# A change to a kernel

A Trainium2 kernel in Tile for eight cores. Each change is traced through the code before it is run; then its result is given, and at the end why.

## The inputs

From the reference program:

~~~python
D_MODEL = 1024
BATCH = 1
SEQ = 1024
DEPTH = 1
MIX_WIDTH = D_MODEL
ATT_WIDTH = MIX_WIDTH // 2
GMLP_WIDTH = MIX_WIDTH - ATT_WIDTH
ATT_HEAD_DIM = 64
N_ATT_HEADS = ATT_WIDTH // ATT_HEAD_DIM
N_GMLP_GROUPS = 8
GMLP_GROUP_DIM = GMLP_WIDTH // N_GMLP_GROUPS
CHUNK = 128
Q_BLOCK = 128
D_FF = 2816
CONV_WIDTH = 3
EPS = 1e-6
Q_END = ATT_WIDTH
K_END = 2 * ATT_WIDTH
V_END = 3 * ATT_WIDTH
U_END = V_END + GMLP_WIDTH
G_END = U_END + GMLP_WIDTH
IN_COLS = G_END + N_ATT_HEADS
kernel_name = "fox_gmlp_convffn_hybrid"
_drawn_inputs = setup_float32
def setup_float32(seed: int = 0) -> dict:
    key = jax.random.key(0)
    ks = jax.random.split(key, 16)
    f32 = jnp.float32
    x = jax.random.normal(ks[0], (BATCH, SEQ, D_MODEL), f32)
    norm_mix_g = 1.0 + 0.02 * jax.random.normal(ks[1], (DEPTH, D_MODEL), f32)
    w_in = jax.random.normal(ks[2], (DEPTH, D_MODEL, IN_COLS), f32) * D_MODEL ** -0.5
    b_forget = 2.0 + 0.5 * jax.random.normal(ks[3], (DEPTH, N_ATT_HEADS), f32)
    gmlp_norm_g = 1.0 + 0.02 * jax.random.normal(ks[4], (DEPTH, GMLP_WIDTH), f32)
    w_spatial = jax.random.normal(ks[5], (DEPTH, N_GMLP_GROUPS, CHUNK, CHUNK), f32) * CHUNK ** -0.5
    b_spatial = 1.0 + 0.1 * jax.random.normal(ks[6], (DEPTH, N_GMLP_GROUPS, CHUNK), f32)
    w_out = jax.random.normal(ks[7], (DEPTH, MIX_WIDTH, D_MODEL), f32) * MIX_WIDTH ** -0.5
    norm_ffn_g = 1.0 + 0.02 * jax.random.normal(ks[8], (DEPTH, D_MODEL), f32)
    w_up = jax.random.normal(ks[9], (DEPTH, D_MODEL, 2 * D_FF), f32) * D_MODEL ** -0.5
    conv_w = jax.random.normal(ks[10], (DEPTH, CONV_WIDTH, 2 * D_FF), f32) * CONV_WIDTH ** -0.5
    conv_b = 0.01 * jax.random.normal(ks[11], (DEPTH, 2 * D_FF), f32)
    w_down = jax.random.normal(ks[12], (DEPTH, D_FF, D_MODEL), f32) * D_FF ** -0.5
    norm_final_g = 1.0 + 0.02 * jax.random.normal(ks[13], (D_MODEL,), f32)
    return {"x": x, "norm_mix_g": norm_mix_g, "w_in": w_in, "b_forget": b_forget,
            "gmlp_norm_g": gmlp_norm_g, "w_spatial": w_spatial, "b_spatial": b_spatial,
            "w_out": w_out, "norm_ffn_g": norm_ffn_g, "w_up": w_up, "conv_w": conv_w,
            "conv_b": conv_b, "w_down": w_down, "norm_final_g": norm_final_g}
def setup_float32(seed=0):
    import zlib
    import numpy as np
    out = dict(_drawn_inputs(seed))
    spreads = {}
    factors = {'norm_mix_g': 3.543,
     'gmlp_norm_g': 8.0,
     'norm_ffn_g': 4.552,
     'conv_b': 22.153,
     'norm_final_g': 7.537}
    for name, (base, spread) in spreads.items():
        noise = np.random.default_rng([zlib.crc32(name.encode()), seed]).standard_normal(out[name].shape)
        drawn = base * np.exp(spread * noise) if base else spread * noise
        out[name] = __import__('jax').numpy.asarray(drawn.astype(out[name].dtype))
    for name, factor in factors.items():
        out[name] = (out[name] * factor).astype(out[name].dtype)
    return out
def setup_inputs():
    return {k: jnp.asarray(v).astype(jnp.bfloat16) for k, v in setup_float32(0).items()}
~~~

## The kernel

This version passes the check below.

~~~python
import concourse.bass as bass
from concourse import mybir
from concourse.libnrt import PhysicalAddress
from concourse.replica_groups import get_dma_mask_from_physical, logical_to_physical_core_id
from concourse.kernels.custom_comms.mesh import tile_mesh_allgather_device, tile_mesh_alltoall_device
AF = mybir.ActivationFunctionType
ALU = mybir.AluOpType
AX = mybir.AxisListType
BF = mybir.dt.bfloat16
F32 = mybir.dt.float32
G8 = [list(range(8))]
EPS = 1e-6
NEG = -1.0e30
def input_shard_spec():
    eight = ("core_a", "core_b", "hbm")
    return {
        "w_spatial": (None, eight, None, None),
        "b_spatial": (None, eight, None),
        "gmlp_norm_g": (None, eight),
        "b_forget": (None, eight),
    }
def kernel(tc, ins, outs):
    nc = tc.nc
    out = outs[0][0]
    x = ins["x"][0]
    w_in = ins["w_in"][0]
    w_out = ins["w_out"][0]
    w_up = ins["w_up"][0]
    w_down = ins["w_down"][0]
    with tc.sbuf_pool(name="sb", bufs=1) as sb, tc.sbuf_pool(name="wk", bufs=2) as wk, tc.psum_pool(
        name="pp", bufs=8
    ) as pp:
        TAGS = {"ps": 5, "nat": 2, "po": 1}
        def ps(dt=F32, shape=(128, 512), tag="ps"):
            return pp.tile(list(shape), dt, tag=tag, name=tag, bufs=TAGS[tag])
        identf = sb.tile([128, 128], F32, name="identf")
        ident = sb.tile([128, 128], BF, name="ident")
        triu = sb.tile([128, 128], F32, name="triu")
        onesf = sb.tile([128, 128], F32, name="onesf")
        onesb = sb.tile([1, 128], BF, name="onesb")
        maskq = sb.tile([128, 128], BF, name="maskq")
        pairs = sb.tile([128, 128], F32, name="pairs")
        epst = sb.tile([128, 1], F32, name="epst")
        zb = sb.tile([128, 512], BF, name="zb")
        w_in_sb = sb.tile([128, 8, 321], BF, name="w_in_sb", tag="early0")
        w_out_sb = sb.tile([128, 8, 1024], BF, name="w_out_sb")
        w_up_sb = sb.tile([128, 8, 704], BF, name="w_up_sb")
        w_dn_sb = [sb.tile([128, 3, 1024], BF, name=f"wd{r}") for r in range(6)] + [None, None]
        xt = sb.tile([128, 4, 1024], BF, name="xt", tag="early1")
        xr = [sb.tile([128, 512], BF, name=f"xr{h}") for h in range(2)]
        rows = sb.tile([17, 128], BF, name="rows")
        prow = sb.tile([1, 1024 + 65], BF, name="prow")
        cw = sb.tile([4, 704], BF, name="cw")
        wsp = sb.tile([128, 128], BF, name="wsp")
        gate = sb.tile([1, 8], BF, name="gate")
        nc.scalar.preload_act_table_set("natural_log_exp_and_others")
        nc.sync.dma_start(out=xt[:, 0, :], in_=x[0:128, :])
        nc.sync.dma_start(out=xt[:, 1, :], in_=x[128:256, :])
        nc.sync.dma_start(out=rows[0:8, :], in_=ins["norm_mix_g"][0].rearrange("(t p) -> t p", p=128))
        nc.sync.dma_start(out=xt[:, 2, :], in_=x[256:384, :])
        nc.sync.dma_start(out=rows[8:16, :], in_=ins["norm_ffn_g"][0].rearrange("(t p) -> t p", p=128))
        nc.sync.dma_start(out=rows[16:17, :], in_=ins["b_spatial"][0])
        nc.sync.dma_start(out=xt[:, 3, :], in_=x[384:512, :])
        pid = nc.sync.partition_id()
        nc.vector.memset(zb[:], 0.0)
        nc.vector.memset(identf[:], 0.0)
        nc.vector.memset(onesf[:], 1.0)
        nc.vector.memset(onesb[:], 1.0)
        nc.vector.memset(epst[:], EPS)
        nc.gpsimd.affine_select(out=identf[:], in_=identf[:], compare_op=ALU.not_equal, fill=1.0, base=0,
                                pattern=[[-1, 128]], channel_multiplier=1)
        nc.vector.tensor_copy(ident[:], identf[:])
        nc.gpsimd.affine_select(out=maskq[:], in_=zb[:, 0:128], compare_op=ALU.is_ge, fill=NEG, base=0,
                                pattern=[[-1, 128]], channel_multiplier=1)
        nc.gpsimd.affine_select(out=triu[:], in_=onesf[:], compare_op=ALU.is_ge, fill=0.0, base=0,
                                pattern=[[1, 128]], channel_multiplier=-1)
        nc.vector.tensor_copy(pairs[:], identf[:])
        nc.vector.tensor_copy(pairs[0:64, 64:128], identf[0:64, 0:64])
        nc.vector.tensor_copy(pairs[64:128, 0:64], identf[64:128, 64:128])
        def load_xr(h):
            for c in range(2):
                nc.sync.dma_start(out=xr[h][c * 64:(c + 1) * 64, :],
                                  in_=x[bass.ds(pid * 64 + h * 512, 64), c * 512:(c + 1) * 512])
        w_in_v = w_in.rearrange("(t p) c -> p t c", p=128)
        def load_w_in():
            nc.sync.dma_start(out=w_in_sb[:, :, 320:321], in_=w_in_v[:, :, bass.ds(pid + 2560, 1)])
            for dst, src in ((128, 1536), (192, 2048), (256, 1024), (0, 0), (64, 512)):
                nc.sync.dma_start(out=w_in_sb[:, :, dst:dst + 64], in_=w_in_v[:, :, bass.ds(pid * 64 + src, 64)])
        nc.gpsimd.dma_start(out=prow[:, 0:64], in_=ins["gmlp_norm_g"][:, :])
        nc.gpsimd.dma_start(out=prow[:, 64:65], in_=ins["b_forget"][:, :])
        nc.gpsimd.dma_start(out=wsp[:], in_=ins["w_spatial"][0, 0])
        nc.gpsimd.dma_start(out=prow[:, 65:65 + 1024], in_=ins["norm_final_g"][:].unsqueeze(0))
        def load_cw():
            for a in range(2):
                nc.sync.dma_start(out=cw[0:3, a * 352:(a + 1) * 352],
                                  in_=ins["conv_w"][0][:, bass.ds(pid * 352 + a * 2816, 352)])
                nc.sync.dma_start(out=cw[3:4, a * 352:(a + 1) * 352],
                                  in_=ins["conv_b"][0:1, bass.ds(pid * 352 + a * 2816, 352)])
        def load_w_out():
            for r in range(0, 8, 4):
                for a in range(2):
                    w_o = w_out[a * 512 + r * 64:a * 512 + r * 64 + 256, :].rearrange("(r p) n -> p r n", p=64)
                    nc.sync.dma_start(out=w_out_sb[a * 64:(a + 1) * 64, r:r + 4], in_=w_o)
        def load_w_up():
            w_up_v = w_up.rearrange("(t p) c -> p t c", p=128)
            for a in range(2):
                nc.sync.dma_start(out=w_up_sb[:, :, a * 352:(a + 1) * 352],
                                  in_=w_up_v[:, :, bass.ds(pid * 352 + a * 2816, 352)])
        def load_w_dn(r0, r1):
            for r in range(r0, r1):
                if r >= 6:
                    w_dn_sb[r] = sb.tile([128, 3, 1024], BF, name=f"wd{r}", tag=f"early{r - 6}")
                nc.sync.dma_start(out=w_dn_sb[r][:, 0:2, :],
                                  in_=w_down[r * 352:r * 352 + 256, :].rearrange("(t p) n -> p t n", p=128))
                nc.sync.dma_start(out=w_dn_sb[r][0:96, 2, :], in_=w_down[r * 352 + 256:r * 352 + 352, :])
        def hold(i, ap):
            nc.sync.dma_start(out=gate[:, i:i + 1], in_=ap)
        par = sb.tile([128, 17], F32, name="par")
        bc65 = sb.tile([128, 65], F32, name="bc65")
        wsT = sb.tile([128, 128], BF, name="wsT")
        def params0():
            p0 = ps()
            nc.tensor.matmul(p0[:, 0:17], lhsT=rows[:], rhs=ident[0:17, 0:17], start=True, stop=True)
            nc.vector.tensor_copy(par[:], p0[:, 0:17])
        def params1():
            p1 = ps()
            nc.tensor.matmul(p1[:, 0:65], lhsT=onesb[:], rhs=prow[:, 0:65], start=True, stop=True)
            nc.vector.tensor_copy(bc65[:], p1[:, 0:65])
            p2 = ps(BF, (128, 1024))
            nc.tensor.transpose(p2[:, 0:128], wsp[:], ident[:])
            nc.vector.tensor_tensor(wsT[:], p2[:, 0:128], triu[:], ALU.mult)
        qa = sb.tile([66, 1024], BF, name="qa")
        ka = sb.tile([66, 1024], BF, name="ka")
        vaug = sb.tile([128, 8, 65], BF, name="vaug")
        uv = sb.tile([128, 8, 128], BF, name="uv")
        z = sb.tile([128, 8], F32, name="z")
        nlf = sb.tile([128, 8], F32, name="nlf")
        pref = sb.tile([128, 9], F32, name="pref")
        chl = sb.tile([128, 8, 2], BF, name="chl")
        mixN = [sb.tile([128, 4, 128], BF, name=f"mixN{h}") for h in range(2)]
        mixT = [sb.tile([128, 512], BF, name=f"mixT{h}") for h in range(2)]
        mixr = [sb.tile([128, 8, 64], BF, name=f"mixr{h}") for h in range(2)]
        h2 = [sb.tile([128, 512], F32, name=f"h2_{h}") for h in range(2)]
        hs0 = [sb.tile([128, 512], BF, name=f"hs0_{h}") for h in range(2)]
        hs = [sb.tile([128, 512], BF, name=f"hsend{h}") for h in range(2)]
        xT = [sb.tile([128, 8, 512], BF, name=f"xT{h}", tag=f"xT{h}") for h in range(2)]
        hr = [sb.tile([128, 8, 512], BF, name=f"hrecv{h}") for h in range(2)]
        hc = sb.tile([128, 6, 2 + 1024], BF, name="hc")
        acts = [sb.tile([128, 3, 512], BF, name=f"acts{h}") for h in range(2)]
        actr = [sb.tile([128, 8, 3, 64], BF, name=f"actr{h}") for h in range(2)]
        osend = [sb.tile([128, 512], BF, name=f"os{h}") for h in range(2)]
        cwT = sb.tile([128, 6, 4], F32, name="cwT")
        gfin = sb.tile([128, 512], F32, name="gfin")
        def fills():
            nc.vector.memset(pref[:, 0:1], 0.0)
            nc.gpsimd.memset(qa[64:66, :], 1.0)
            nc.gpsimd.memset(vaug[:, :, 64:65], 1.0)
            nc.gpsimd.memset(hc[:, :, 0:2], 0.0)
            for h in range(2):
                nc.gpsimd.memset(acts[h][96:128, 2, :], 0.0)
        def rsqrt_mean(dst, src, dim):
            nc.scalar.activation(dst, src, AF.Ln, scale=1.0 / dim, bias=epst[:])
            nc.scalar.activation(dst, dst, AF.Exp, scale=-0.5)
        def sumsq(src):
            junk = wk.tile([128, 512], BF, name="junk2", tag="junk2")
            s1 = wk.tile([128, 1], F32, name="s1", tag="s1")
            nc.scalar.activation(junk[:], src, AF.Square, accum_out=s1[:])
            return s1
        def row_rstd(s1, pr=None):
            p = ps()
            nc.tensor.matmul(p[:, 0:1], lhsT=(pairs if pr is None else pr)[:], rhs=s1[:], start=True, stop=True)
            s3 = wk.tile([128, 1], F32, name="s3", tag="s3")
            rsqrt_mean(s3[:], p[:, 0:1], 1024.0)
            return s3
        nts = {}
        def nt_hn(key, src, s3):
            nts[key] = wk.tile([128, 512], BF, name="hn", tag="hn")
            nc.vector.tensor_scalar(nts[key][:], src, s3[:], None, ALU.mult)
        def nt_tr(key):
            tp = ps(BF, (128, 4, 2, 64))
            for d in range(4):
                nc.tensor.transpose(tp[:, d], nts[key][:, d * 128:(d + 1) * 128], ident[:])
            nts[key] = tp
        def nt_ev(key, gain, dst):
            nc.vector.tensor_tensor(dst.rearrange("p (c d f) -> p d c f", c=2, d=4), nts[key][:],
                                    gain.rearrange("p (c d) -> p d c", c=2).unsqueeze(3).to_broadcast(
                                        [128, 4, 2, 64]), ALU.mult)
        def gather(dst, src):
            tile_mesh_allgather_device(tc, dst, src, "R p f -> S p R f", replica_groups=G8)
        xs = {}
        def x_sq(t):
            junk = wk.tile([128, 1024], BF, name="junk4", tag="junk4", bufs=1)
            s1 = wk.tile([128, 1], F32, name="s1x", tag="s1x", bufs=4)
            s3 = wk.tile([128, 1], F32, name="s3x", tag="s3x", bufs=4)
            nc.scalar.activation(junk[:], xt[:, t, :], AF.Square, accum_out=s1[:])
            rsqrt_mean(s3[:], s1[:], 1024.0)
            xs[t] = s3
        def x_hn(t):
            hn = wk.tile([128, 1024], BF, name="hn4", tag="pt", bufs=3)
            nc.vector.tensor_scalar(hn[:], xt[:, t, :], xs[t][:], None, ALU.mult)
            xs[t] = hn
        def x_tr(t):
            tp = ps(BF, (128, 8, 128))
            for k in range(8):
                nc.tensor.transpose(tp[:, k], xs[t][:, k * 128:(k + 1) * 128], ident[:])
            xs[t] = tp
        def x_ev(t):
            nc.vector.tensor_tensor(xT[0][:, :, t * 128:(t + 1) * 128], xs[t][:],
                                    par[:, 0:8].unsqueeze(2).to_broadcast([128, 8, 128]), ALU.mult)
        def stage0_send(h):
            nt_ev("x", par[:, 0:8], hs0[h][:])
            tile_mesh_allgather_device(tc, xT[h][:].rearrange("p k (r f) -> p k r f", r=8),
                                       hs0[h][:].rearrange("p (k f) -> p k f", k=8), "R p k f -> S p k R f",
                                       replica_groups=G8)
        def warm(n, src):
            p = ps()
            for i in range(n):
                nc.tensor.matmul(p[:], lhsT=ident[:], rhs=src, start=(i == 0), stop=(i == n - 1))
        pns = {}
        def nat(h, t):
            if t % 2 == 0:
                pns[h, t // 2] = ps(F32, (128, 2, 193), "nat")
            pn = pns[h, t // 2]
            for kt in range(8):
                nc.tensor.matmul(pn[:, t % 2, :], lhsT=xT[h][:, kt, t * 128:(t + 1) * 128],
                                 rhs=w_in_sb[:, kt, 128:321], start=(kt == 0), stop=(kt == 7))
        def zadd(h, tt):
            T = 4 * h + 2 * tt
            nc.vector.tensor_scalar(z[:, T:T + 2], pns[h, tt][:, :, 192], bc65[:, 64:65], None, ALU.add)
        def vcopy(h):
            for tt in range(2):
                T = 4 * h + 2 * tt
                nc.vector.tensor_copy(vaug[:, T:T + 2, 0:64], pns[h, tt][:, :, 128:192])
        def gelu(h, tt):
            T = 4 * h + 2 * tt
            nc.scalar.activation(uv[:, T:T + 2, :], pns[h, tt][:, :, 0:128], AF.Gelu_apprx_tanh)
        def qk(h, k0, k1):
            if k0 == 0:
                pns[h, "q"] = ps()
            for kt in range(k0, k1):
                nc.tensor.matmul(pns[h, "q"][:], lhsT=w_in_sb[:, kt, 0:128], rhs=xT[h][:, kt, :],
                                 start=(kt == 0), stop=(kt == 7))
        def qk_out(h):
            cols = slice(h * 512, h * 512 + 512)
            pq = pns[h, "q"]
            nc.scalar.mul(qa[0:64, cols], pq[0:64, :], 0.125)
            nc.scalar.copy(ka[0:64, cols], pq[64:128, :])
        def forget1(h):
            t4 = slice(4 * h, 4 * h + 4)
            ab = wk.tile([128, 4], F32, name="ab", tag="ab")
            ex = wk.tile([128, 4], F32, name="ex", tag="ex")
            ln = wk.tile([128, 4], F32, name="ln", tag="ln")
            mn = wk.tile([128, 4], F32, name="mn", tag="mn")
            nc.vector.tensor_scalar(mn[:], z[:, t4], 0.0, None, ALU.min)
            nc.vector.scalar_tensor_tensor(ab[:], mn[:], 2.0, z[:, t4], ALU.mult, ALU.subtract)
            nc.scalar.activation(ex[:], ab[:], AF.Exp)
            nc.scalar.activation(ln[:], ex[:], AF.Ln, bias=1.0)
            pns[h, "f"] = (ln, mn)
        def forget2(h):
            t4 = slice(4 * h, 4 * h + 4)
            ln, mn = pns[h, "f"]
            nc.vector.tensor_tensor(nlf[:, t4], ln[:], mn[:], ALU.subtract)
            nc.vector.tensor_tensor_scan(pref[:, 4 * h + 1:4 * h + 5], onesf[:, 0:4], nlf[:, t4],
                                         pref[:, 4 * h:4 * h + 1], ALU.mult, ALU.add)
            pc = ps()
            nc.tensor.matmul(pc[:, 0:4], lhsT=triu[:], rhs=nlf[:, t4], start=True, stop=False)
            nc.tensor.matmul(pc[:, 0:4], lhsT=onesf[:], rhs=pref[:, t4], start=False, stop=True)
            nc.vector.tensor_copy(chl[:, t4, 0], pc[:, 0:4])
            nc.vector.tensor_tensor(chl[:, t4, 1], pc[:, 0:4], chl[:, t4, 0], ALU.subtract)
        def crow(h):
            pr = ps()
            for t in range(4):
                nc.tensor.matmul(pr[64:66, t * 128:(t + 1) * 128], lhsT=chl[:, 4 * h + t, :], rhs=ident[:],
                                 start=True, stop=True)
            nc.vector.tensor_copy(ka[64:66, h * 512:h * 512 + 512], pr[64:66, :])
        vns = [None, None]
        def gmlp1a_v(h):
            t4 = slice(4 * h, 4 * h + 4)
            sq = wk.tile([128, 4, 64], F32, name="sq", tag="sq")
            nc.vector.tensor_tensor(sq[:], uv[:, t4, 64:128], uv[:, t4, 64:128], ALU.mult)
            sg_ss = wk.tile([128, 4], F32, name="sg_ss", tag="sg_ss")
            nc.vector.reduce_sum(sg_ss[:], sq[:], axis=AX.X)
            pns[h, "ss"] = sg_ss
            vg = wk.tile([128, 4, 64], F32, name="vg", tag="vg")
            nc.vector.tensor_tensor(vg[:], uv[:, t4, 64:128], bc65[:, 0:64].unsqueeze(1).to_broadcast([128, 4, 64]),
                                    ALU.mult)
            pns[h, "vg"] = vg
        def gmlp1a_s(h):
            rs = wk.tile([128, 4], F32, name="sg_rs", tag="sg_rs")
            rsqrt_mean(rs[:], pns[h, "ss"][:], 64.0)
            pns[h, "rs"] = rs
        def gmlp1b(h):
            vns[h] = wk.tile([128, 4, 64], BF, name="vn", tag="vn")
            nc.vector.tensor_tensor(vns[h][:], pns[h, "vg"][:],
                                    pns[h, "rs"][:].unsqueeze(2).to_broadcast([128, 4, 64]), ALU.mult)
        def gmlp2(h):
            t4 = slice(4 * h, 4 * h + 4)
            pm = ps(F32, (128, 4, 64))
            nc.tensor.matmul(pm[:], lhsT=wsT[:], rhs=vns[h][:], start=True, stop=True)
            nc.vector.scalar_tensor_tensor(mixN[h][:, :, 64:128], pm[:], par[:, 16:17], uv[:, t4, 0:64], ALU.add,
                                           ALU.mult)
        pts, ptTs, pos = {}, {}, [None, None]
        def att_s(h, i):
            T = 4 * h + i
            parts = []
            for c in range(h + 1):
                w = 512 if c < h else (i + 1) * 128
                p = ps()
                nc.tensor.matmul(p[:, 0:w], lhsT=qa[:, T * 128:T * 128 + 128], rhs=ka[:, c * 512:c * 512 + w],
                                 start=True, stop=(c < h))
                if c == h:
                    nc.tensor.matmul(p[:, w - 128:w], lhsT=ident[:], rhs=maskq[:], start=False, stop=True)
                parts.append((p, c, w))
            pts[h, i] = parts
        def att_m(h, i):
            mx = wk.tile([128, 2], F32, name="mx", tag="mx", bufs=4)
            for p, c, w in pts[h, i]:
                nc.vector.reduce_max(mx[:, c:c + 1], p[:, 0:w], axis=AX.X, negate=True)
            if h:
                nc.vector.tensor_tensor(mx[:, 0:1], mx[:, 0:1], mx[:, 1:2], ALU.min)
            pts[h, i, "m"] = mx
        def att_e(h, i):
            pt = wk.tile([128, 1024], BF, name="pt", tag="pt", bufs=3)
            for p, c, w in pts[h, i]:
                nc.scalar.activation(pt[:, c * 512:c * 512 + w], p[:, 0:w], AF.Exp, bias=pts[h, i, "m"][:, 0:1])
            pts[h, i] = pt
        def att_t(h, i):
            n = 4 * h + i + 1
            tp = ps(BF, (128, 1024))
            for j in range(n):
                nc.tensor.transpose(tp[:, j * 128:(j + 1) * 128], pts[h, i][:, j * 128:(j + 1) * 128], ident[:])
            pts[h, i] = tp
        def att_c(h, i):
            n = 4 * h + i + 1
            pT = wk.tile([128, 1024], BF, name="ptT", tag="ptT", bufs=3)
            nc.vector.tensor_copy(pT[:, 0:n * 128], pts[h, i][:, 0:n * 128])
            ptTs[h, i] = pT
        def att_v(h, i):
            n = 4 * h + i + 1
            if i == 0:
                pos[h] = ps(F32, (128, 4, 65), "po")
            for j in range(n):
                nc.tensor.matmul(pos[h][:, i, :], lhsT=ptTs[h, i][:, j * 128:(j + 1) * 128], rhs=vaug[:, j, :],
                                 start=(j == 0), stop=(j == n - 1))
        def finish_mix(h):
            rec = wk.tile([128, 4], F32, name="rec", tag="rec")
            nc.vector.reciprocal(rec[:], pos[h][:, :, 64])
            nc.vector.tensor_tensor(mixN[h][:, :, 0:64], pos[h][:, :, 0:64],
                                    rec[:].unsqueeze(2).to_broadcast([128, 4, 64]), ALU.mult)
            tp = ps(BF, (128, 4, 128))
            for t in range(4):
                nc.tensor.transpose(tp[:, t, :], mixN[h][:, t, :], ident[:])
            nc.vector.tensor_copy(mixT[h][:].rearrange("p (a b) -> p a b", a=4), tp[:])
        def exchange1(h):
            tile_mesh_alltoall_device(tc, mixr[h][:], mixT[h][:].rearrange("p (s f) -> p s f", s=8),
                                      "R p S f -> S p R f", replica_groups=G8)
        s1s, s3s = [None, None], [None, None]
        def stage3_mm(h):
            p = ps()
            for r in range(8):
                for c in range(2):
                    nc.tensor.matmul(p[c * 64:(c + 1) * 64, :], lhsT=mixr[h][:, r, :],
                                     rhs=w_out_sb[:, r, c * 512:(c + 1) * 512], start=(r == 0), stop=(r == 7))
            s1s[h] = p
        def stage3_add(h):
            nc.vector.tensor_tensor(h2[h][:], s1s[h][:], xr[h][:], ALU.add)
            s1s[h] = sumsq(h2[h][:])
        def stage3_rs(h):
            s3s[h] = row_rstd(s1s[h])
        def stage3_hn(h):
            nt_hn(h, h2[h][:], s3s[h])
        def stage3_send(h):
            nt_ev(h, par[:, 8:16], hs[h][:])
            gather(hr[h][:], hs[h][:])
        def conv_params():
            pw = ps()
            for ct in range(6):
                n = 96 if ct % 3 == 2 else 128
                c0 = (ct // 3) * 352 + (ct % 3) * 128
                nc.tensor.matmul(pw[0:n, ct * 4:ct * 4 + 4], lhsT=cw[:, c0:c0 + n], rhs=ident[0:4, 0:4], start=True,
                                 stop=True)
            for a in range(2):
                nc.vector.tensor_copy(cwT[:, a * 3:a * 3 + 2, :].rearrange("p a b -> p (a b)"),
                                      pw[:, a * 12:a * 12 + 8])
                nc.vector.tensor_copy(cwT[0:96, a * 3 + 2, :], pw[0:96, a * 12 + 8:a * 12 + 12])
            pg = ps()
            for c in range(2):
                nc.tensor.matmul(pg[c * 64:(c + 1) * 64, :], lhsT=onesb[:, 0:64],
                                 rhs=prow[:, 65 + c * 512:65 + (c + 1) * 512], start=True, stop=True)
            nc.scalar.copy(gfin[:], pg[:])
        ys = {}
        ups = {}
        def up_mm(h, ft, a, k0=0, k1=8):
            n = 96 if ft == 2 else 128
            c0 = a * 352 + ft * 128
            if k0 == 0:
                ups[h, ft, a] = ps()
            for kt in range(k0, k1):
                nc.tensor.matmul(ups[h, ft, a][0:n, :], lhsT=w_up_sb[:, kt, c0:c0 + n],
                                 rhs=hr[h][:, :, kt * 64:(kt + 1) * 64], start=(kt == 0), stop=(kt == 7))
        def up_post(h, ft, a):
            b = 2 + h * 512
            n = 96 if ft == 2 else 128
            ct = a * 3 + ft
            p = ups[h, ft, a]
            nc.scalar.copy(hc[0:n, ct, b:b + 512], p[0:n, :])
            y0 = wk.tile([128, 512], BF, name="y0", tag="y0")
            y1 = wk.tile([128, 512], BF, name="y1", tag="y1")
            y2 = wk.tile([128, 512], BF, name="y2", tag="y2")
            nc.scalar.activation(y0[0:n], p[0:n, :], AF.Identity, scale=cwT[0:n, ct, 2:3], bias=cwT[0:n, ct, 3:4])
            nc.vector.scalar_tensor_tensor(y1[0:n], hc[0:n, ct, b - 1:b + 511], cwT[0:n, ct, 1:2], y0[0:n],
                                           ALU.mult, ALU.add)
            nc.vector.scalar_tensor_tensor(y2[0:n], hc[0:n, ct, b - 2:b + 510], cwT[0:n, ct, 0:1], y1[0:n],
                                           ALU.mult, ALU.add)
            ys[a] = y2
        def up(h, ft, a):
            up_mm(h, ft, a)
            up_post(h, ft, a)
        def glu(h, ft):
            n = 96 if ft == 2 else 128
            sl = wk.tile([128, 512], BF, name="sl", tag="sl")
            nc.scalar.activation(sl[0:n], ys[1][0:n], AF.Silu)
            nc.vector.tensor_tensor(acts[h][0:n, ft, :], sl[0:n], ys[0][0:n], ALU.mult)
        def stage4(h):
            for ft in range(3):
                up(h, ft, 1)
                up(h, ft, 0)
                glu(h, ft)
        def exchange3(h):
            tile_mesh_alltoall_device(tc, actr[h][:], acts[h][:].rearrange("p t (s f) -> p t s f", s=8),
                                      "R p t S f -> S p R t f", replica_groups=G8)
        def norm_out(p, res, n, dst, pr):
            h3 = wk.tile([128, 512], F32, name="h3", tag="h3")
            nc.vector.tensor_tensor(h3[:, 0:n], p, res, ALU.add)
            junk = wk.tile([128, 512], BF, name="junk2", tag="junk2")
            s1 = wk.tile([128, 1], F32, name="s1", tag="s1")
            nc.scalar.activation(junk[:, 0:n], h3[:, 0:n], AF.Square, accum_out=s1[:])
            s3 = row_rstd(s1, pr)
            return h3, s3
        def stage5(h):
            p = ps()
            for r in range(8):
                for t in range(3):
                    n = 96 if t == 2 else 128
                    for c in range(2):
                        nc.tensor.matmul(p[c * 64:(c + 1) * 64, :], lhsT=actr[h][0:n, r, t, :],
                                         rhs=w_dn_sb[r][0:n, t, c * 512:(c + 1) * 512], start=(r == 0 and t == 0),
                                         stop=(r == 7 and t == 2))
            h3, s3 = norm_out(p[:], h2[h][:], 512, None, pairs)
            nc.vector.scalar_tensor_tensor(osend[h][:], h3[:], s3[:], gfin[:], ALU.mult, ALU.mult)
        def send_root(cc, h):
            for arm in tc.SwitchCoreId([mybir.EngineType.Pool]):
                rank = arm.logical % 8
                root = PhysicalAddress.from_phys(
                    logical_to_physical_core_id(arm.logical - rank, arm.node_id_4), node_id=arm.node_id_4)
                cc.remote_dma(hr[h][:, rank, :], osend[h][:], remote_sem=cc.sems[h], pid=root.pnc,
                              routing_id=root.rid,
                              dma_engine_mask=get_dma_mask_from_physical(arm.pa.phys, root.phys))
                if rank == 0:
                    cc.wait_inc(cc.sems[h], 96, acquire=[hr[h][:]])
        def send_all(cc, h):
            inc = cc.remote_dma_broadcast_einops(hr[h][:], osend[h][:], remote_sem=cc.sems[h],
                                                 repeat="R p f -> S p R f")
            cc.wait_inc(cc.sems[h], inc, acquire=[hr[h][:]])
        def store(h):
            for c in range(2):
                o = out[h * 512:(h + 1) * 512, c * 512:(c + 1) * 512].rearrange("(r p) n -> p r n", p=64)
                nc.sync.dma_start(out=o, in_=hr[h][c * 64:(c + 1) * 64])
        E = mybir.EngineType
        with tc.manual_schedule(engines={E.PE, E.Activation, E.DVE, E.SP}):
            fills()
            warm(3, zb[:])
            x_sq(0)
            x_sq(1)
            x_hn(0)
            params0()
            x_tr(0)
            load_xr(1)
            load_w_in()
            x_sq(2)
            x_hn(1)
            x_tr(1)
            x_ev(0)
            x_sq(3)
            x_hn(2)
            x_tr(2)
            x_ev(1)
            xr1s = sumsq(xr[1][:])
            x_hn(3)
            x_tr(3)
            x_ev(2)
            xr1s = row_rstd(xr1s)
            warm(2, zb[:])
            nt_hn("x", xr[1][:], xr1s)
            x_ev(3)
            nt_tr("x")
            nat(0, 0)
            stage0_send(1)
            params1()
            nat(0, 1)
            load_xr(0)
            load_cw()
            hold(0, xT[1][0:1, 0, 0:1])
            load_w_out()
            nat(0, 2)
            zadd(0, 0)
            nat(0, 3)
            zadd(0, 1)
            forget1(0)
            qk(0, 0, 5)
            forget2(0)
            qk(0, 5, 8)
            gelu(0, 0)
            gelu(0, 1)
            vcopy(0)
            qk_out(0)
            nc.scalar.preload_act_table_set("natural_log_exp_and_others")
            crow(0)
            gmlp1a_v(0)
            nat(1, 0)
            att_s(0, 0)
            att_s(0, 1)
            att_m(0, 0)
            att_e(0, 0)
            att_s(0, 2)
            att_m(0, 1)
            att_e(0, 1)
            att_s(0, 3)
            nat(1, 1)
            att_m(0, 2)
            att_e(0, 2)
            att_t(0, 0)
            att_m(0, 3)
            att_e(0, 3)
            gmlp1a_s(0)
            att_c(0, 0)
            nat(1, 2)
            att_t(0, 1)
            att_c(0, 1)
            att_v(0, 0)
            att_t(0, 2)
            att_c(0, 2)
            att_v(0, 1)
            att_t(0, 3)
            att_c(0, 3)
            att_v(0, 2)
            gmlp1b(0)
            att_v(0, 3)
            gmlp2(0)
            zadd(1, 0)
            nat(1, 3)
            finish_mix(0)
            exchange1(0)
            hold(2, mixr[0][0:1, 0, 0:1])
            load_w_up()
            load_w_dn(0, 1)
            zadd(1, 1)
            forget1(1)
            qk(1, 0, 5)
            forget2(1)
            qk(1, 5, 8)
            gelu(1, 0)
            gelu(1, 1)
            vcopy(1)
            qk_out(1)
            nc.scalar.preload_act_table_set("natural_log_exp_and_others")
            crow(1)
            gmlp1a_v(1)
            gmlp1a_s(1)
            stage3_mm(0)
            gmlp1b(1)
            stage3_add(0)
            att_s(1, 0)
            att_m(1, 0)
            att_s(1, 1)
            stage3_rs(0)
            att_e(1, 0)
            gmlp2(1)
            stage3_hn(0)
            nt_tr(0)
            att_m(1, 1)
            stage3_send(0)
            att_e(1, 1)
            att_t(1, 0)
            att_s(1, 2)
            att_c(1, 0)
            att_m(1, 2)
            att_e(1, 2)
            att_t(1, 1)
            att_c(1, 1)
            att_v(1, 0)
            att_s(1, 3)
            att_m(1, 3)
            att_e(1, 3)
            att_t(1, 2)
            att_c(1, 2)
            att_v(1, 1)
            conv_params()
            att_v(1, 2)
            att_t(1, 3)
            att_c(1, 3)
            up_mm(0, 0, 1, 0, 4)
            att_v(1, 3)
            up_mm(0, 0, 1, 4, 8)
            finish_mix(1)
            exchange1(1)
            hold(4, hr[0][0:1, 0, 0:1])
            load_w_dn(1, 3)
            hold(3, mixr[1][0:1, 0, 0:1])
            load_w_dn(3, 4)
            up_post(0, 0, 1)
            up_mm(0, 0, 0)
            stage3_mm(1)
            stage3_add(1)
            up_mm(0, 1, 1, 0, 6)
            stage3_rs(1)
            up_mm(0, 1, 1, 6, 8)
            stage3_hn(1)
            up_mm(0, 1, 0, 0, 4)
            nt_tr(1)
            stage3_send(1)
            up_mm(0, 1, 0, 4, 8)
            up_post(0, 0, 0)
            glu(0, 0)
            up_post(0, 1, 1)
            up_post(0, 1, 0)
            glu(0, 1)
            up(0, 2, 1)
            up(0, 2, 0)
            glu(0, 2)
            exchange3(0)
            hold(5, hr[1][0:1, 0, 0:1])
            load_w_dn(4, 8)
            stage4(1)
            exchange3(1)
            nc.scalar.preload_act_table_set("natural_log_exp_and_others")
            with tc.collective(replica_groups=G8, shared_outs=[hr[0][:], hr[1][:]], sems=2) as cc:
                stage5(0)
                send_root(cc, 0)
                store(0)
                stage5(1)
                send_all(cc, 1)
                store(1)
~~~

## The check

Each version is built for the chip and then run in the instruction-level simulator with its race detector on. The run must end, and the outputs must be finite and agree with the reference within bounds. A version can fail by a data race, a semaphore race, a deadlock, NaN or inf, wrong values, a read of memory that it has not written, or a refusal by the build. The simulator fills memory that was never written with NaN and refuses most reads of bytes that still belong to an earlier tile. Tile gives a tile its slot at its first write; tiles of one tag take their slots in the order in which the code first writes them, while other ready work may be reordered; a deadlock over slots is found when the kernel is built. The race detector takes semaphore waits and drains, with what follows from them, as order. Queue order serves between TensorE's matmuls and transposes, except in the row-tile case below; on another engine it does not order a compute instruction's write after an earlier compute instruction's read, whatever the distance. It also counts as data races, when nothing orders them, two engines on one PSUM bank and 32-partition quadrant, reads included; two matmuls from different row tiles of one tiling mode into one bank and quadrant; and two Pool instructions in which different Q7 cores both read or both write the same 16 partitions, the cores being counted from each operand's start partition. A wait on an engine's compute instruction covers its earlier compute instructions. Most reads of SBUF or PSUM bytes last written under another tensor's name are refused, padding included.

## Change 1, to the kernel above

~~~diff
--- before.py
+++ after.py
@@ -27,10 +27,11 @@
     w_out = ins["w_out"][0]
     w_up = ins["w_up"][0]
     w_down = ins["w_down"][0]
+    E = mybir.EngineType
     with tc.sbuf_pool(name="sb", bufs=1) as sb, tc.sbuf_pool(name="wk", bufs=2) as wk, tc.psum_pool(
         name="pp", bufs=8
-    ) as pp:
-        TAGS = {"ps": 5, "nat": 2, "po": 1}
+    ) as pp, tc.manual_schedule(engines={E.PE, E.Activation, E.DVE, E.SP}):
+        TAGS = {"ps": 4, "nat": 3, "po": 1}
         def ps(dt=F32, shape=(128, 512), tag="ps"):
             return pp.tile(list(shape), dt, tag=tag, name=tag, bufs=TAGS[tag])
         identf = sb.tile([128, 128], F32, name="identf")
@@ -240,11 +241,18 @@
             for kt in range(k0, k1):
                 nc.tensor.matmul(pns[h, "q"][:], lhsT=w_in_sb[:, kt, 0:128], rhs=xT[h][:, kt, :],
                                  start=(kt == 0), stop=(kt == 7))
-        def qk_out(h):
+        def qk_out(h, i):
             cols = slice(h * 512, h * 512 + 512)
             pq = pns[h, "q"]
-            nc.scalar.mul(qa[0:64, cols], pq[0:64, :], 0.125)
-            nc.scalar.copy(ka[0:64, cols], pq[64:128, :])
+            if i == 0:
+                if h:
+                    nc.scalar.mul(qa[0:64, cols], pq[0:64, :], 0.125)
+                else:
+                    nc.vector.tensor_scalar(qa[0:64, cols], pq[0:64, :], 0.125, None, ALU.mult)
+            elif h:
+                nc.scalar.copy(ka[0:64, cols], pq[64:128, :])
+            else:
+                nc.vector.tensor_copy(ka[0:64, cols], pq[64:128, :])
         def forget1(h):
             t4 = slice(4 * h, 4 * h + 4)
             ab = wk.tile([128, 4], F32, name="ab", tag="ab")
@@ -326,14 +334,17 @@
             pts[h, i] = pt
         def att_t(h, i):
             n = 4 * h + i + 1
-            tp = ps(BF, (128, 1024))
+            tp = ps(BF, (128, 1024), "nat" if h else "ps")
             for j in range(n):
                 nc.tensor.transpose(tp[:, j * 128:(j + 1) * 128], pts[h, i][:, j * 128:(j + 1) * 128], ident[:])
             pts[h, i] = tp
         def att_c(h, i):
             n = 4 * h + i + 1
             pT = wk.tile([128, 1024], BF, name="ptT", tag="ptT", bufs=3)
-            nc.vector.tensor_copy(pT[:, 0:n * 128], pts[h, i][:, 0:n * 128])
+            if h and i < 2:
+                nc.scalar.copy(pT[:, 0:n * 128], pts[h, i][:, 0:n * 128])
+            else:
+                nc.vector.tensor_copy(pT[:, 0:n * 128], pts[h, i][:, 0:n * 128])
             ptTs[h, i] = pT
         def att_v(h, i):
             n = 4 * h + i + 1
@@ -355,13 +366,14 @@
             tile_mesh_alltoall_device(tc, mixr[h][:], mixT[h][:].rearrange("p (s f) -> p s f", s=8),
                                       "R p S f -> S p R f", replica_groups=G8)
         s1s, s3s = [None, None], [None, None]
-        def stage3_mm(h):
-            p = ps()
-            for r in range(8):
+        def stage3_mm(h, r0=0, r1=8):
+            if r0 == 0:
+                s1s[h] = ps()
+            p = s1s[h]
+            for r in range(r0, r1):
                 for c in range(2):
                     nc.tensor.matmul(p[c * 64:(c + 1) * 64, :], lhsT=mixr[h][:, r, :],
                                      rhs=w_out_sb[:, r, c * 512:(c + 1) * 512], start=(r == 0), stop=(r == 7))
-            s1s[h] = p
         def stage3_add(h):
             nc.vector.tensor_tensor(h2[h][:], s1s[h][:], xr[h][:], ALU.add)
             s1s[h] = sumsq(h2[h][:])
@@ -466,178 +478,178 @@
             for c in range(2):
                 o = out[h * 512:(h + 1) * 512, c * 512:(c + 1) * 512].rearrange("(r p) n -> p r n", p=64)
                 nc.sync.dma_start(out=o, in_=hr[h][c * 64:(c + 1) * 64])
-        E = mybir.EngineType
-        with tc.manual_schedule(engines={E.PE, E.Activation, E.DVE, E.SP}):
-            fills()
-            warm(3, zb[:])
-            x_sq(0)
-            x_sq(1)
-            x_hn(0)
-            params0()
-            x_tr(0)
-            load_xr(1)
-            load_w_in()
-            x_sq(2)
-            x_hn(1)
-            x_tr(1)
-            x_ev(0)
-            x_sq(3)
-            x_hn(2)
-            x_tr(2)
-            x_ev(1)
-            xr1s = sumsq(xr[1][:])
-            x_hn(3)
-            x_tr(3)
-            x_ev(2)
-            xr1s = row_rstd(xr1s)
-            warm(2, zb[:])
-            nt_hn("x", xr[1][:], xr1s)
-            x_ev(3)
-            nt_tr("x")
-            nat(0, 0)
-            stage0_send(1)
-            params1()
-            nat(0, 1)
-            load_xr(0)
-            load_cw()
-            hold(0, xT[1][0:1, 0, 0:1])
-            load_w_out()
-            nat(0, 2)
-            zadd(0, 0)
-            nat(0, 3)
-            zadd(0, 1)
-            forget1(0)
-            qk(0, 0, 5)
-            forget2(0)
-            qk(0, 5, 8)
-            gelu(0, 0)
-            gelu(0, 1)
-            vcopy(0)
-            qk_out(0)
-            nc.scalar.preload_act_table_set("natural_log_exp_and_others")
-            crow(0)
-            gmlp1a_v(0)
-            nat(1, 0)
-            att_s(0, 0)
-            att_s(0, 1)
-            att_m(0, 0)
-            att_e(0, 0)
-            att_s(0, 2)
-            att_m(0, 1)
-            att_e(0, 1)
-            att_s(0, 3)
-            nat(1, 1)
-            att_m(0, 2)
-            att_e(0, 2)
-            att_t(0, 0)
-            att_m(0, 3)
-            att_e(0, 3)
-            gmlp1a_s(0)
-            att_c(0, 0)
-            nat(1, 2)
-            att_t(0, 1)
-            att_c(0, 1)
-            att_v(0, 0)
-            att_t(0, 2)
-            att_c(0, 2)
-            att_v(0, 1)
-            att_t(0, 3)
-            att_c(0, 3)
-            att_v(0, 2)
-            gmlp1b(0)
-            att_v(0, 3)
-            gmlp2(0)
-            zadd(1, 0)
-            nat(1, 3)
-            finish_mix(0)
-            exchange1(0)
-            hold(2, mixr[0][0:1, 0, 0:1])
-            load_w_up()
-            load_w_dn(0, 1)
-            zadd(1, 1)
-            forget1(1)
-            qk(1, 0, 5)
-            forget2(1)
-            qk(1, 5, 8)
-            gelu(1, 0)
-            gelu(1, 1)
-            vcopy(1)
-            qk_out(1)
-            nc.scalar.preload_act_table_set("natural_log_exp_and_others")
-            crow(1)
-            gmlp1a_v(1)
-            gmlp1a_s(1)
-            stage3_mm(0)
-            gmlp1b(1)
-            stage3_add(0)
-            att_s(1, 0)
-            att_m(1, 0)
-            att_s(1, 1)
-            stage3_rs(0)
-            att_e(1, 0)
-            gmlp2(1)
-            stage3_hn(0)
-            nt_tr(0)
-            att_m(1, 1)
-            stage3_send(0)
-            att_e(1, 1)
-            att_t(1, 0)
-            att_s(1, 2)
-            att_c(1, 0)
-            att_m(1, 2)
-            att_e(1, 2)
-            att_t(1, 1)
-            att_c(1, 1)
-            att_v(1, 0)
-            att_s(1, 3)
-            att_m(1, 3)
-            att_e(1, 3)
-            att_t(1, 2)
-            att_c(1, 2)
-            att_v(1, 1)
-            conv_params()
-            att_v(1, 2)
-            att_t(1, 3)
-            att_c(1, 3)
-            up_mm(0, 0, 1, 0, 4)
-            att_v(1, 3)
-            up_mm(0, 0, 1, 4, 8)
-            finish_mix(1)
-            exchange1(1)
-            hold(4, hr[0][0:1, 0, 0:1])
-            load_w_dn(1, 3)
-            hold(3, mixr[1][0:1, 0, 0:1])
-            load_w_dn(3, 4)
-            up_post(0, 0, 1)
-            up_mm(0, 0, 0)
-            stage3_mm(1)
-            stage3_add(1)
-            up_mm(0, 1, 1, 0, 6)
-            stage3_rs(1)
-            up_mm(0, 1, 1, 6, 8)
-            stage3_hn(1)
-            up_mm(0, 1, 0, 0, 4)
-            nt_tr(1)
-            stage3_send(1)
-            up_mm(0, 1, 0, 4, 8)
-            up_post(0, 0, 0)
-            glu(0, 0)
-            up_post(0, 1, 1)
-            up_post(0, 1, 0)
-            glu(0, 1)
-            up(0, 2, 1)
-            up(0, 2, 0)
-            glu(0, 2)
-            exchange3(0)
-            hold(5, hr[1][0:1, 0, 0:1])
-            load_w_dn(4, 8)
-            stage4(1)
-            exchange3(1)
-            nc.scalar.preload_act_table_set("natural_log_exp_and_others")
-            with tc.collective(replica_groups=G8, shared_outs=[hr[0][:], hr[1][:]], sems=2) as cc:
-                stage5(0)
-                send_root(cc, 0)
-                store(0)
-                stage5(1)
-                send_all(cc, 1)
-                store(1)
+        fills()
+        warm(4, zb[:])
+        x_sq(0)
+        x_sq(1)
+        params0()
+        x_hn(0)
+        x_tr(0)
+        load_xr(1)
+        load_w_in()
+        x_sq(2)
+        x_hn(1)
+        x_tr(1)
+        x_ev(0)
+        x_sq(3)
+        x_hn(2)
+        x_tr(2)
+        x_ev(1)
+        warm(2, zb[:])
+        xr1s = sumsq(xr[1][:])
+        x_hn(3)
+        x_tr(3)
+        x_ev(2)
+        xr1s = row_rstd(xr1s)
+        nat(0, 0)
+        x_ev(3)
+        nt_hn("x", xr[1][:], xr1s)
+        nat(0, 1)
+        nt_tr("x")
+        stage0_send(1)
+        nat(0, 2)
+        params1()
+        load_xr(0)
+        load_cw()
+        hold(0, xT[1][0:1, 0, 0:1])
+        load_w_out()
+        nat(0, 3)
+        zadd(0, 0)
+        zadd(0, 1)
+        forget1(0)
+        qk(0, 0, 8)
+        qk_out(0, 0)
+        forget2(0)
+        gelu(0, 0)
+        gelu(0, 1)
+        nc.scalar.preload_act_table_set("natural_log_exp_and_others")
+        qk_out(0, 1)
+        crow(0)
+        vcopy(0)
+        gmlp1a_v(0)
+        att_s(0, 0)
+        att_s(0, 1)
+        att_m(0, 0)
+        att_e(0, 0)
+        att_s(0, 2)
+        att_m(0, 1)
+        att_e(0, 1)
+        att_s(0, 3)
+        nat(1, 0)
+        att_m(0, 2)
+        att_e(0, 2)
+        att_t(0, 0)
+        att_m(0, 3)
+        att_e(0, 3)
+        gmlp1a_s(0)
+        att_c(0, 0)
+        nat(1, 1)
+        att_t(0, 1)
+        att_c(0, 1)
+        att_v(0, 0)
+        att_t(0, 2)
+        att_c(0, 2)
+        att_v(0, 1)
+        nat(1, 2)
+        att_t(0, 3)
+        att_c(0, 3)
+        att_v(0, 2)
+        gmlp1b(0)
+        att_v(0, 3)
+        gmlp2(0)
+        nat(1, 3)
+        finish_mix(0)
+        exchange1(0)
+        hold(2, mixr[0][0:1, 0, 0:1])
+        load_w_up()
+        load_w_dn(0, 1)
+        zadd(1, 0)
+        zadd(1, 1)
+        qk(1, 0, 8)
+        gelu(1, 0)
+        gelu(1, 1)
+        vcopy(1)
+        nc.scalar.preload_act_table_set("natural_log_exp_and_others")
+        forget1(1)
+        qk_out(1, 0)
+        qk_out(1, 1)
+        gmlp1a_v(1)
+        stage3_mm(0, 0, 3)
+        forget2(1)
+        stage3_mm(0, 3, 6)
+        crow(1)
+        stage3_mm(0, 6, 8)
+        gmlp1a_s(1)
+        stage3_add(0)
+        att_s(1, 0)
+        att_m(1, 0)
+        att_s(1, 1)
+        stage3_rs(0)
+        att_e(1, 0)
+        stage3_hn(0)
+        nt_tr(0)
+        att_m(1, 1)
+        stage3_send(0)
+        att_e(1, 1)
+        gmlp1b(1)
+        att_t(1, 0)
+        gmlp2(1)
+        att_s(1, 2)
+        att_c(1, 0)
+        att_m(1, 2)
+        att_e(1, 2)
+        att_t(1, 1)
+        att_c(1, 1)
+        att_v(1, 0)
+        att_s(1, 3)
+        att_m(1, 3)
+        att_e(1, 3)
+        att_t(1, 2)
+        att_c(1, 2)
+        att_v(1, 1)
+        conv_params()
+        att_v(1, 2)
+        att_t(1, 3)
+        att_c(1, 3)
+        up_mm(0, 0, 1, 0, 4)
+        att_v(1, 3)
+        up_mm(0, 0, 1, 4, 8)
+        finish_mix(1)
+        exchange1(1)
+        hold(4, hr[0][0:1, 0, 0:1])
+        load_w_dn(1, 3)
+        hold(3, mixr[1][0:1, 0, 0:1])
+        load_w_dn(3, 4)
+        up_post(0, 0, 1)
+        up_mm(0, 0, 0)
+        stage3_mm(1)
+        stage3_add(1)
+        up_mm(0, 1, 1, 0, 6)
+        stage3_rs(1)
+        up_mm(0, 1, 1, 6, 8)
+        stage3_hn(1)
+        up_mm(0, 1, 0, 0, 4)
+        nt_tr(1)
+        stage3_send(1)
+        up_mm(0, 1, 0, 4, 8)
+        up_post(0, 0, 0)
+        glu(0, 0)
+        up_post(0, 1, 1)
+        up_post(0, 1, 0)
+        glu(0, 1)
+        up(0, 2, 1)
+        up(0, 2, 0)
+        glu(0, 2)
+        exchange3(0)
+        hold(5, hr[1][0:1, 0, 0:1])
+        load_w_dn(4, 8)
+        stage4(1)
+        exchange3(1)
+        nc.scalar.preload_act_table_set("natural_log_exp_and_others")
+        with tc.collective(replica_groups=G8, shared_outs=[hr[0][:], hr[1][:]], sems=2) as cc:
+            stage5(0)
+            send_root(cc, 0)
+            store(0)
+            stage5(1)
+            send_all(cc, 1)
+            store(1)
~~~

### Trace

1. Hunks in order.
 - `E` moves up, and `tc.manual_schedule(...)` now encloses the loads, memsets and copies of the setup as well as the body. `TAGS` goes from ps 5, nat 2, po 1 to ps 4, nat 3, po 1.
 - `qk_out` takes an index. For h=0 its halves run on DVE; for h=1 on ACT. It touches `qa`, `ka` and the q tile.
 - `att_t` uses tag "nat" for h=1.
 - `att_c` runs on ACT for h=1, i<2.
 - `stage3_mm` takes a range r0..r1 and keeps its tile in `s1s[h]`.
 - The body is dedented and reordered: warm 4, later nat and params, unsplit qk, later vcopy, crow(1) inside stage3_mm(0), and gmlp1b(1)/gmlp2(1) later.

2. Bank total: 4+3+1 = 8, one bank each. The largest tiles are (128,1024) BF = 2048 bytes and (128,512) F32 = 2048 bytes; a nat tile is 2*193*4 = 1544. All fit a bank, as does a transpose tile in "nat". Space closes.

3. Setup under the manual schedule. Does an early reader come before its writer in program order? `identf` is memset on DVE, changed by Pool, then copied into `ident` on DVE; `maskq` takes `zb`, memset earlier. SP issues its loads in code order, and none waits for later work. Nothing there forms a cycle.

4. `qk_out` for h=0: `nc.vector.tensor_scalar(qa[0:64, cols], pq[0:64, :], 0.125, None, ALU.mult)` has one PSUM input and a BF SBUF output. `nc.vector.tensor_copy(ka[0:64, cols], pq[64:128, :])` likewise has one PSUM input, which the Trainium skill's PSUM page permits on VectorE. `ka[64:66]` comes from `crow(0)` and `qa[64:66]` from `fills`, all before `att_s(0, 0)`. Both halves are emitted before attention. Legal.

5. `att_c` on ACT: reads `pts[1,0]` after the transposes, writes pT in SBUF, ordinary copy with dependencies from Tile. Is the order on ACT consistent? `att_c(1,0)` is emitted after `att_t(1,0)`, whose input came from `att_e(1,0)`, earlier on ACT. No backward wait.

6. nat slots, 3. First writes: (0,0), (0,1), (1,0), (1,1), then T10, T11, T12, T13.
 - (1,1) is first written at `nat(1, 2)`. It needs (0,0) finished; its readers zadd, gelu and `vcopy(0)` were all emitted before the first `att_s(0, 0)`.
 - T10 needs (0,1), freed by the same calls. T11 needs (1,0), freed by `vcopy(1)`.
 - T12 needs (1,1), also freed by `vcopy(1)`. T13 needs T10, freed by `att_c(1, 0)`, emitted well before `att_t(1, 3)`.
 Tag nat closes.

7. ps slots, 4. On engines held to program order, a new tile is safe if at most three older tiles have their last reader later in the program. First part:
 - x_tr(0), x_tr(1) live; x_ev(0) frees one; x_tr(2) makes two; x_ev(1) frees; `warm(2)` has no reader and frees itself; x_tr(3) makes two.
 - row_rstd for x: read at once inside the call. nt_tr("x"): one, freed by `stage0_send(1)`.
 - qk(0): one until `qk_out(0, 1)`; `forget2` and `crow` each add at most one.
 - att h=0: att_s(0,0), att_s(0,1) are two tiles; e(0,0) frees; s(0,2) two; e(0,1) frees; s(0,3) two; e(0,2) frees; t(0,0) two. At most two.
 Fine so far.

8. Second half, h=1. qk(1) is one until `qk_out(1, 1)`. `stage3_mm(0, 0, 3)` opens one; `forget2(1)` adds one and frees it; `crow(1)` the same. `stage3_add(0)` reads the stage3 tile on DVE, its last reader: 0 live.
 Does the split accumulation survive crow between? start occurs only at r=0 in its own bank, stop at r=7, and crow has another bank, so the sum is kept.

9. Now `att_s(1, 0)`. `for c in range(h + 1)` with h=1 gives two trips: c=0, w=512, and c=1, w=128; each calls `p = ps()`. Live: 2. `att_m(1, 0)` only reads them on DVE; the later reader is `att_e`, `nc.scalar.activation(pt[...], p[:, 0:w], AF.Exp, ...)`. `att_s(1, 1)` has c=0, w=512 and c=1, w=256: two more. Live: 4, all four slots of the tag.

10. Next line: `stage3_rs(0)`, which is `row_rstd(s1s[h])`, whose `p = ps()` is a fifth tile: `nc.tensor.matmul(p[:, 0:1], ...)`. Can a slot be free there? The earliest release is that of the (1,0) tiles, at `att_e(1, 0)`, emitted after `stage3_rs(0)`.

11. Follow the wait. On PE the row_rstd matmul waits for a slot. On ACT `rsqrt_mean(s3[:], p[:, 0:1], 1024.0)` issues Ln on that p, so Ln waits for the matmul. `att_e(1, 0)` stands behind Ln on ACT, and `manual_schedule` names PE, Activation, DVE and SP, so ACT keeps the code's order. The matmul waits for att_e, att_e is behind Ln, and Ln waits for the matmul: a cycle.
 Does the bank count of the passing code agree? There ps was 5: the four score tiles plus the row_rstd tile are exactly 5, so the same sequence fitted. The change removed that fifth bank, and moving att_t(1) to nat frees nothing at this point, because `att_t(1, 0)` comes later.

12. Could the cycle be avoided by another slot? "ps" tiles take `bufs=TAGS[tag]` = 4 and do not borrow from nat. The stage3 tile is already released and not counted. There is no other escape in the printed lines.

13. Remaining places, briefly. After att_e(1,0): nt_tr(0) makes three. Later up_mm(0,0,0), stage3_mm(1) make two; up_mm(0,1,1) and row_rstd three; up_mm(0,1,0) and nt_tr(1) four: exactly fits. stage4 needs one at a time. gmlp2(1) reads `vns[1]` written by gmlp1b(1) just before. No other fault appears.

14. Weighing: the slot cycle at `stage3_rs(0)` holds for the emitted order on PE and ACT, does not depend on timing, and is met when the build allocates slots, before any simulation. The one uncertainty is whether the schedule really holds ACT to code order. The forecast is a deadlock found by the build.

Verdict before the run: it deadlocks (chance of passing: 8 in 100).

### Result

The version deadlocked.

~~~text
concourse.bass_interp.DeadlockException: Deadlock detected!
Tile ps_619 (needed by I-620, InstMatmult from kernel.py::172) is waiting for a slot of tag 'ps' (without tag= or offset=, a tile's tag is its name) of pool 'pp' (bufs=4); all of that tag's slots are held by ps_605, ps_607, ps_614, ps_616.
If the tiles on a line above must be live at the same time, raise bufs= for their tag or give some of them another tag.
Core 0, ins I-622, InstActivation from kernel.py::163 deadlocked waiting for instruction I-620, InstMatmult from kernel.py::172 to complete in instruction I-622
Core 0, ins I-623, InstActivation from kernel.py::164 deadlocked waiting for instruction I-622, InstActivation from kernel.py::163 to complete in instruction I-623
Core 0, ins I-625, InstActivation from kernel.py::333 deadlocked waiting for instruction I-623, InstActivation from kernel.py::164 to start in instruction I-625
Core 0, ins I-626, InstActivation from kernel.py::333 deadlocked waiting for instruction I-625, InstActivation from kernel.py::333 to start in instruction I-626
Core 0, ins I-628, InstTensorScalarPtr from kernel.py::179 deadlocked waiting for instruction I-623, InstActivation from kernel.py::164 to complete in instruction I-628
Core 0, ins I-630, InstMatmult from kernel.py::183 deadlocked waiting for instruction I-628, InstTensorScalarPtr from kernel.py::179 to complete in instruction I-630
Core 0, ins I-630, InstMatmult from kernel.py::183 deadlocked waiting for instruction I-620, InstMatmult from kernel.py::172 to start in instruction I-630
Core 0, ins I-631, InstMatmult from kernel.py::183 deadlocked waiting for instruction I-628, InstTensorScalarPtr from kernel.py::179 to complete in instruction I-631
Core 0, ins I-631, InstMatmult from kernel.py::183 deadlocked waiting for instruction I-630, InstMatmult from kernel.py::183 to start in instruction I-631
Core 0, ins I-631, InstMatmult from kernel.py::183 deadlocked waiting for instruction I-620,
~~~

## Trying a fix

Step 11 holds: `ps_619` is its fifth tile, requested by I-620; I-622 is its Ln, I-625 and I-626 are the Exps of `att_e(1, 0)`. The four holders match step 9's scores. Exchanging the two calls frees two slots without an extra bank.

~~~diff
--- before.py
+++ after.py
@@ -585,6 +585,6 @@
         att_m(1, 0)
         att_s(1, 1)
+        att_e(1, 0)
         stage3_rs(0)
-        att_e(1, 0)
         stage3_hn(0)
         nt_tr(0)
~~~

The Exps need only the scores and `att_m(1, 0)`, so they can finish and free two of four slots without waiting for the row matmul. `nt_tr(0)` then makes three live tiles. The later peak is four at `nt_tr(1)`, released by `stage3_send(1)`. The nat, po, pt and ptT tags also close. The remaining risk is a race or an inexact count in the reordered body, which the deadlock hid. Chance of passing: 88 in 100.

The patched version passed the check.

The pass confirms that exchanging `stage3_rs(0)` and `att_e(1, 0)` cures the fault, in the simulator and not on a chip. All of change 1 is kept: the order of those two calls was already in the kernel above, and the patch alters it in addition. Given up is the chance for the row matmul to start before the first Exp of `att_e(1, 0)`. The row matmul may still come to its slot wait before the Exps have run, but that wait now ends, since neither Exp depends on the row matmul. By the count, `stage3_rs(0)` before `att_s(1, 1)` would also do; no run tested it.

## Why change 1 failed

An allocation must find a slot whose release does not itself depend on that allocation. The message shows the slot wait, and the code under `manual_schedule` gives the order on each engine. Before the change `ps` had five slots, which held the four score tiles and the row tile together, so the old order was safe.

On a chip. The build stops while the instructions are being ordered, so no program exists and nothing reaches a chip.

The trace in hindsight. Steps 9 to 11 decided it, and the message repeats their chain. Step 10's "The earliest release is that of the (1,0) tiles" is right, recounted. Step 13's "nt_tr(0) makes three" and "four: exactly fits" hold too, and the patched version passed with both counts unchanged.

Step 1's "later nat and params" is false in part: `params0()` now precedes `x_hn(0)`, and `nat(0, 0)` and `nat(0, 1)` now precede `nt_tr("x")`, so these moved earlier. The slot counts do not rest on it.

Step 14's doubt, whether ACT is held to code order, is settled by I-625 waiting for I-623 to start.

To carry over. When a change lowers a tag's `bufs`, adds tiles to it or moves its first writes or readers under a fixed engine order, count that tag's live tiles at every new allocation, including those inside helpers such as `row_rstd`. Where all slots are held, check that the release that the new tile waits for does not depend, through data or engine order, on that tile's own first write.
